# A change to a kernel

A Trainium2 kernel in Tile. Each change is traced through the code before it is run; then its result is given, and at the end why.

## The reference

~~~python
import jax, jax.numpy as jnp
from jax import lax
import numpy as np
D_MODEL = 2048
BATCH = 1
SEQ = 512
DEPTH = 1
DEC_BATCH = 8
DEC_SEQ = 4
PAST_LEN = 4096
PAGE_SIZE = 128
D_MIX = D_MODEL
W_A = D_MIX // 2
W_B = D_MIX - W_A
HGRN_EXPAND = 128
H_A = W_A // HGRN_EXPAND
DK = HGRN_EXPAND
DV = W_A // H_A
CONV_W = 3
N_META = 16
CHUNK = 64
EPS = 1e-6
F_FLOOR = 1e-30
SPLITS = (W_A, W_A, W_A, W_A, W_B, W_B, W_B, W_B)
D_IN = sum(SPLITS)
kernel_name = "hymba_hgrn2_shortconv_decode_step"
def rmsnorm(x, w):
    xf = x.astype(jnp.float32)
    y = xf * lax.rsqrt(jnp.mean(xf * xf, axis=-1, keepdims=True) + EPS)
    return (y * w.astype(jnp.float32)).astype(x.dtype)
def hgrn_chunk(S, inp):
    q, k, g, v = inp
    L = q.shape[1]
    G = jnp.cumsum(g, axis=1)
    causal = jnp.tril(jnp.ones((L, L), dtype=bool))[None, :, :, None, None]
    diff = G[:, :, None] - G[:, None, :]
    decay = jnp.where(causal, jnp.exp(jnp.minimum(diff, 0.0)), 0.0)
    A = jnp.sum(q[:, :, None] * k[:, None] * decay, axis=-1)
    o = (jnp.einsum('btsh,bshv->bthv', A, v)
         + jnp.einsum('bthk,bhkv->bthv', q * jnp.exp(G), S))
    G_last = G[:, -1]
    S_new = (jnp.exp(G_last)[..., None] * S
             + jnp.einsum('bshk,bshv->bhkv', k * jnp.exp(G_last[:, None] - G), v))
    return S_new, o
def hgrn_prompt(q, k, g, v):
    Bn = q.shape[0]
    S0 = jnp.zeros((Bn, H_A, DK, DV), jnp.float32)
    S, o_meta = hgrn_chunk(S0, (q[:, :N_META], k[:, :N_META], g[:, :N_META], v[:, :N_META]))
    def to_chunks(a):
        r = a[:, N_META:]
        n = r.shape[1] // CHUNK
        return r.reshape(Bn, n, CHUNK, *r.shape[2:]).swapaxes(0, 1)
    S, o_rest = lax.scan(hgrn_chunk, S, (to_chunks(q), to_chunks(k), to_chunks(g), to_chunks(v)))
    o_rest = o_rest.swapaxes(0, 1).reshape(Bn, -1, H_A, DV)
    return jnp.concatenate([o_meta, o_rest], axis=1), S
def short_conv(u, buf, w):
    T = u.shape[1]
    pad = jnp.concatenate([buf.astype(u.dtype), u], axis=1)
    y = sum(w[j] * pad[:, j:j + T] for j in range(CONV_W))
    return y, pad[:, -(CONV_W - 1):]
def mixer_layer(h, l, S0, buf, prompt, w_in, conv_w, lb_param, hgrn_norm_w, w_out,
                pre_norm_w, post_norm_w):
    Bn, T, _ = h.shape
    hn = rmsnorm(h, pre_norm_w[l])
    proj = jnp.einsum('btd,de->bte', hn, w_in[l]).astype(jnp.float32)
    q, fz, i, za, bg, cg, xt, zb = jnp.split(proj, list(np.cumsum(SPLITS)[:-1]), axis=-1)
    lb_w = jax.nn.softmax(lb_param.astype(jnp.float32), axis=0)
    lb_all = jnp.cumsum(lb_w, axis=0) - lb_w[0]
    lb = lb_all[l].reshape(H_A, DK)
    fz = fz.reshape(Bn, T, H_A, DK)
    f = lb + (1.0 - lb) * jax.nn.sigmoid(fz)
    log_f = jnp.log(jnp.maximum(f, F_FLOOR))
    k = (1.0 - lb) * jax.nn.sigmoid(-fz)
    q = q.reshape(Bn, T, H_A, DK)
    v = i.reshape(Bn, T, H_A, DV)
    if prompt:
        o, S = hgrn_prompt(q, k, log_f, v)
    else:
        S, o = hgrn_chunk(S0.astype(jnp.float32), (q, k, log_f, v))
    o = rmsnorm(o, hgrn_norm_w[l]).reshape(Bn, T, W_A) * jax.nn.silu(za)
    if prompt:
        buf = jnp.zeros((Bn, CONV_W - 1, W_B), jnp.float32)
    c, new_buf = short_conv(cg * xt, buf, conv_w[l].astype(jnp.float32))
    yb = bg * c * jax.nn.silu(zb)
    mix = jnp.einsum('bte,ed->btd', jnp.concatenate([o, yb], axis=-1).astype(h.dtype), w_out[l])
    h = h + rmsnorm(mix, post_norm_w[l])
    return h, S, new_buf
def setup_inputs(seed: int = 0) -> dict:
    key = jax.random.key(seed)
    ks = jax.random.split(key, 12)
    f32 = jnp.float32
    return {
        "x_prompt": jax.random.normal(ks[0], (BATCH, SEQ, D_MODEL), f32),
        "x_sample": jax.random.normal(ks[1], (DEC_BATCH, DEC_SEQ, D_MODEL), f32),
        "state_hgrn": 0.5 * jax.random.normal(ks[2], (DEPTH, DEC_BATCH, H_A, DK, DV), f32),
        "state_conv": jax.random.normal(ks[3], (DEPTH, DEC_BATCH, CONV_W - 1, W_B), f32),
        "meta_tokens": jax.random.normal(ks[4], (N_META, D_MODEL), f32),
        "w_in": jax.random.normal(ks[5], (DEPTH, D_MODEL, D_IN), f32) * D_MODEL ** -0.5,
        "conv_w": jax.random.normal(ks[6], (DEPTH, CONV_W, W_B), f32) * CONV_W ** -0.5,
        "lb_param": 0.5 * jax.random.normal(ks[7], (DEPTH, H_A * DK), f32),
        "hgrn_norm_w": 1.0 + 0.02 * jax.random.normal(ks[8], (DEPTH, DV), f32),
        "w_out": jax.random.normal(ks[9], (DEPTH, D_MIX, D_MODEL), f32) * D_MIX ** -0.5,
        "pre_norm_w": 1.0 + 0.02 * jax.random.normal(ks[10], (DEPTH, D_MODEL), f32),
        "post_norm_w": 1.0 + 0.02 * jax.random.normal(ks[11], (DEPTH, D_MODEL), f32),
    }
def reference(x_prompt, x_sample, state_hgrn, state_conv, meta_tokens, w_in, conv_w, lb_param,
              hgrn_norm_w, w_out, pre_norm_w, post_norm_w):
    Bp = x_prompt.shape[0]
    meta = jnp.broadcast_to(meta_tokens[None].astype(x_prompt.dtype), (Bp, N_META, D_MODEL))
    hp = jnp.concatenate([meta, x_prompt], axis=1)
    hs = x_sample
    Sp_list, bp_list, Ss_list, bs_list = [], [], [], []
    for l in range(DEPTH):
        hp, Sp, bp = mixer_layer(hp, l, None, None, True, w_in, conv_w, lb_param, hgrn_norm_w,
                                 w_out, pre_norm_w, post_norm_w)
        hs, Ss, bs = mixer_layer(hs, l, state_hgrn[l], state_conv[l], False, w_in, conv_w,
                                 lb_param, hgrn_norm_w, w_out, pre_norm_w, post_norm_w)
        Sp_list.append(Sp.astype(x_prompt.dtype))
        bp_list.append(bp.astype(x_prompt.dtype))
        Ss_list.append(Ss.astype(state_hgrn.dtype))
        bs_list.append(bs.astype(state_conv.dtype))
    y_prompt = hp[:, N_META:]
    y_sample = hs
    new_hgrn_prompt = jnp.stack(Sp_list)
    new_conv_prompt = jnp.stack(bp_list)
    new_hgrn_sample = jnp.stack(Ss_list)
    new_conv_sample = jnp.stack(bs_list)
    return (y_prompt, y_sample, new_hgrn_prompt, new_conv_prompt, new_hgrn_sample, new_conv_sample)
_drawn_inputs = setup_inputs
def setup_inputs(seed=0):
    import zlib
    import numpy as np
    out = dict(_drawn_inputs(seed))
    spreads = {}
    factors = {}
    for name, (base, spread) in spreads.items():
        noise = np.random.default_rng([zlib.crc32(name.encode()), seed]).standard_normal(out[name].shape)
        drawn = base * np.exp(spread * noise) if base else spread * noise
        out[name] = __import__('jax').numpy.asarray(drawn.astype(out[name].dtype))
    for name, factor in factors.items():
        out[name] = (out[name] * factor).astype(out[name].dtype)
    return out
~~~

## The kernel

This version passes the check below.

~~~python
from contextlib import ExitStack
import concourse.bass as bass
import concourse.tile as tile
from concourse import mybir
from concourse.masks import make_identity
from concourse._compat import with_exitstack
F32 = mybir.dt.float32
F32R = mybir.dt.float32r
I32 = mybir.dt.int32
U8 = mybir.dt.uint8
AF = mybir.ActivationFunctionType
ALU = mybir.AluOpType
PSUM = bass.MemoryType.PSUM
P = 128
D = 2048
KT = D // P
SEQ = 512
NM = 16
NB = 8
TS = 4
NS = NB * TS
H = 8
LS = NM
L0 = NM + NS
TOK = NM + NS + SEQ
NOUT = NS + SEQ
HALF = L0 + SEQ // 2
W = SEQ // 2
MS = SEQ
EPS = 1e-6
FLOOR = 1e-30
KC = 8
LEVELS = (1, 2, 4, 8, 16, 32, 64)
KI = (0, 2, 1, 3)
QI = (2, 0, 3, 1)
EARLY = 7
class _InOrder:
    def __init__(self, tc, eng):
        self.tc, self.eng = tc, eng
    def __getattr__(self, name):
        op = getattr(self.eng, name)
        return lambda *a, **k: self.tc.keep_in_program_order(op(*a, **k))
@with_exitstack
def hymba_kernel(
    ctx: ExitStack,
    tc: tile.TileContext,
    x_prompt, x_sample, state_hgrn, state_conv, meta_tokens, w_in, conv_w, lb_param,
    hgrn_norm_w, w_out, pre_norm_w, post_norm_w, masks, bmask,
    y_prompt, y_sample, ns_hgrn_p, ns_conv_p, ns_hgrn_s, ns_conv_s,
):
    nc = tc.nc
    V, A, G, T = (_InOrder(tc, e) for e in (nc.vector, nc.scalar, nc.gpsimd, nc.tensor))
    const = ctx.enter_context(tc.tile_pool(name="const", bufs=1))
    wpool = ctx.enter_context(tc.tile_pool(name="wpool", bufs=1))
    mixp = ctx.enter_context(tc.tile_pool(name="mixp", bufs=1))
    ps_mm = ctx.enter_context(tc.tile_pool(name="ps_mm", bufs=3, space=PSUM))
    mid = ExitStack()
    ps_lv = mid.enter_context(tc.tile_pool(name="ps_lv", bufs=2, space=PSUM))
    ps_o = mid.enter_context(tc.tile_pool(name="ps_o", bufs=1, space=PSUM))
    ps_tr = mid.enter_context(tc.tile_pool(name="ps_tr", bufs=2, space=PSUM))
    xin = ExitStack()
    xpool = xin.enter_context(tc.tile_pool(name="xpool", bufs=1, side="right"))
    xh = xpool.tile([P, KT, TOK], F32R, name="xh")
    xl = xpool.tile([P, KT, TOK], F32R, name="xl")
    mixf = mixp.tile([P, KT, NOUT], F32, name="mixf")
    flat = mixf.rearrange("p e t -> p (e t)")
    pre = ExitStack()
    xr = pre.enter_context(tc.tile_pool(name="xr", bufs=1))
    XT = [(0, 96), (96, 200), (200, HALF), (HALF, HALF + P), (HALF + P, TOK)]
    xraw = [xr.tile([b - a, D], F32, name=f"xraw{i}") for i, (a, b) in enumerate(XT)]
    def load_x(i):
        a, b = XT[i]
        if i == 0:
            nc.sync.dma_start(xraw[0][L0:b], x_prompt[0, 0:b - L0])
            nc.sync.dma_start(wpr, pre_norm_w[0].rearrange("(r c) -> r c", c=P))
            nc.sync.dma_start(xraw[0][0:NM], meta_tokens)
            nc.sync.dma_start(xraw[0][LS:L0], x_sample.rearrange("b t d -> (b t) d"))
        else:
            nc.sync.dma_start(xraw[i], x_prompt[0, a - L0:b - L0])
    wts = {}
    raws = {}
    w2d = w_in[0]
    cols = [g * 1024 + i * P for i in range(H) for g in (1, 0, 2, 3, 5, 6, 4, 7)]
    nld = npr = 0
    def wide(t):
        return t.rearrange("p (k two) e -> p k (two e)", two=2)
    def load_to(n):
        nonlocal nld
        while nld < min(n, len(cols) + KT):
            i = nld
            nld += 1
            raws[i] = []
            for kc in range(KT // KC):
                raw = wpool.tile([P, KC, P], F32, name=f"raw_{i}_{kc}", tag="raw", bufs=4)
                if i < len(cols):
                    to, c0 = raw, cols[i]
                    src = w2d[kc * KC * P:(kc + 1) * KC * P, c0:c0 + P]
                else:
                    to = wide(raw)
                    dp, c = divmod((i - len(cols)) * 2 + kc, 4)
                    src = w_out[0][c * SEQ:(c + 1) * SEQ, dp * W:(dp + 1) * W]
                nc.sync.dma_start(to, src.rearrange("(k p) e -> p k e", p=P))
                raws[i].append(raw)
    def prep_chunk(i, kc, sub):
        raw = raws[i][kc]
        wh = wpool.tile([P, KC, P], F32R, name=f"wh_{i}_{kc}", tag="wh", bufs=4)
        wl = wpool.tile([P, KC, P], F32R, name=f"wl_{i}_{kc}", tag="wl", bufs=4)
        A.copy(wh, raw)
        sub.tensor_tensor(wl, raw, wh.bitcast(F32), op=ALU.subtract)
        wts.setdefault(i, []).append((wh, wl))
    def prep_to(n):
        nonlocal npr
        load_to(n)
        while npr < min(n, len(cols) + KT):
            for kc in range(KT // KC):
                prep_chunk(npr, kc, V)
            raws.pop(npr)
            npr += 1
    ident = const.tile([P, P], F32, name="ident")
    make_identity(nc, ident)
    epst = const.tile([P, 1], F32, name="epst")
    V.memset(epst, EPS)
    mask = const.tile([P, 8, W], U8, name="mask")
    bm = const.tile([3 * NS, NB], F32, name="bm")
    cst = const.tile([P, 8, 18], F32, name="cst")
    lbp = xr.tile([8, P], F32, name="lbp")
    wpr = xr.tile([16, P], F32, name="wpr")
    rest = const.tile([32, P], F32, name="rest")
    V.memset(rest, 0.0)
    load_x(0)
    load_x(1)
    load_x(2)
    load_to(1)
    load_to(2)
    load_x(3)
    load_x(4)
    nc.sync.dma_start(lbp, lb_param[0].rearrange("(r c) -> r c", c=P))
    nc.sync.dma_start(rest[0:24], conv_w[0].rearrange("j (r c) -> (j r) c", c=P))
    nc.sync.dma_start(rest[24:25], hgrn_norm_w)
    scr = flat[0:NB * 2, 3 * D:3 * D + 1024]
    nc.sync.dma_start(scr, state_conv[0].rearrange("b j c -> (b j) c"))
    maskf = flat[:, 2 * D:2 * D + 1024].rearrange("p (l c) -> p l c", c=P)
    nc.sync.dma_start(maskf, masks)
    nc.sync.dma_start(bm, bmask)
    par = const.tile([P, P], F32, name="par")
    wpre = par[:, 0:16]
    lb = par[:, 32:40]
    oml = par[:, 40:48]
    hnw = par[:, 88:89]
    A.activation(par[:, 127:128], epst, AF.Sqrt)
    warm = ps_mm.tile([P, SEQ], F32, name="warm", tag="mm")
    def keep_busy(n):
        for _ in range(n):
            T.matmul(warm[:, 0:P], ident, ident, start=True, stop=True)
    keep_busy(8)
    pt = ps_o.tile([P, SEQ], F32, name="pt_pre", tag="o")
    def cw(j, c):
        return par[:, 64 + j * 8 + c:64 + j * 8 + c + 1]
    def rsq(s, ss, n, p, scale):
        z = const.tile([P, 4], F32, name="rsq_z", tag="rsq_z", bufs=3)[:p, 0:n]
        u = const.tile([P, 4], F32, name="rsq_u", tag="rsq_u", bufs=3)[:p, 0:n]
        A.activation(s, ss, AF.Sqrt, bias=epst[0:p], scale=scale)
        V.tensor_scalar(z, ss, -0.5 * scale, -0.5 * EPS, op0=ALU.mult, op1=ALU.add)
        V.reciprocal(s, s)
        V.tensor_tensor(u, s, s, op=ALU.mult)
        V.tensor_tensor(u, u, z, op=ALU.mult)
        V.scalar_tensor_tensor(s, u, 1.5, s, op0=ALU.add, op1=ALU.mult)
    ssp = const.tile([P, 2, 5], F32, name="ssp")
    rst = const.tile([P, 5], F32, name="rst")
    ones = xpool.tile([P, P], F32, name="ones")
    rB = xpool.tile([P, TOK], F32, name="rB")
    r2B = xpool.tile([P, TOK], F32, name="r2B")
    V.memset(ones, 1.0)
    V.memset(ssp, 1.0)
    junk, junk2 = flat[:, 0:D // 2], flat[:, D:D + D // 2]
    def norm_x(i):
        n = XT[i][1] - XT[i][0]
        x = xraw[i]
        A.activation(junk[:n], x[:, 0:D // 2], AF.Square, accum_out=ssp[:n, 0, i:i + 1])
        V.scalar_tensor_tensor(junk2[:n], x[:, D // 2:D], 1.0, x[:, D // 2:D], op0=ALU.mult,
                               op1=ALU.mult, accum_out=ssp[:n, 1, i:i + 1])
    def scales(tiles):
        c0, c1 = XT[tiles[0]][0], XT[tiles[-1]][1]
        n = max(XT[i][1] - XT[i][0] for i in tiles)
        sl = slice(tiles[0], tiles[-1] + 1)
        ss, r = ssp[:n, 0, sl], rst[:n, sl]
        V.tensor_tensor(ss, ss, ssp[:n, 1, sl], op=ALU.add)
        rsq(r, ss, len(tiles), n, 1.0 / D)
        dgs = []
        for i in tiles:
            n = XT[i][1] - XT[i][0]
            dg = xr.tile([n, n], F32, name=f"dg{i}")
            V.tensor_scalar(dg, ident[0:n, 0:n], rst[:n, i:i + 1], None, op0=ALU.mult)
            dgs.append(dg)
        pr = ps_o.tile([P, SEQ], F32, name=f"pr{tiles[0]}", tag="o")
        def spread_():
            for i, dg in zip(tiles, dgs):
                a, b = XT[i]
                T.matmul(pr[:, a - c0:b - c0], ones[0:b - a], dg, start=True, stop=True)
            A.activation(rB[:, c0:c1], pr[:, 0:c1 - c0], AF.Copy)
            A.activation(r2B[:, c0:c1], pr[:, 0:c1 - c0], AF.Square)
        return spread_
    def turn_x(tiles, k):
        c0, c1 = XT[tiles[0]][0], XT[tiles[-1]][1]
        pool, tag = ((ps_tr, "tr"), (ps_lv, "lv"))[k % 2]
        pt = pool.tile([P, SEQ], F32, name=f"xt{tiles[0]}_{k}", tag=tag)[:, 0:c1 - c0]
        for i in tiles:
            a, b = XT[i]
            T.transpose(pt[:, a - c0:b - c0], xraw[i][:, k * P:(k + 1) * P], ident[0:b - a, 0:b - a])
        A.activation(xh[:, k, c0:c1], pt, AF.Identity, scale=wpre[:, k:k + 1])
        V.scalar_tensor_tensor(xl[:, k, c0:c1], pt, wpre[:, k:k + 1], xh[:, k, c0:c1].bitcast(F32),
                               op0=ALU.mult, op1=ALU.subtract)
    side = {"gen": None, "every": 0, "n": 0}
    def start(gen, every):
        side.update(gen=gen, every=every, n=0)
    def tick():
        side["n"] += 1
        if side["gen"] is not None and side["n"] % side["every"] == 0:
            if next(side["gen"], 0) == 0:
                side["gen"] = None
    def mmtile(n, lo, hf, pool=ps_mm, tag="mm"):
        c0, c1 = ((lo, HALF), (HALF, TOK))[hf]
        return pool.tile([P, SEQ], F32, name=f"mm{n}_{hf}", tag=tag)[:, 0:c1 - c0], c0, c1
    def mmk(n, out, k):
        o, c0, c1 = out
        wh, wl = (t[:, k % KC, :] for t in wts[n][k // KC])
        T.matmul(o, wh, xh[:, k, c0:c1], start=(k == 0), stop=False)
        T.matmul(o, wh, xl[:, k, c0:c1], start=False, stop=False)
        T.matmul(o, wl, xh[:, k, c0:c1], start=False, stop=(k == KT - 1))
    def projh(n, lo, hf):
        out = mmtile(n, lo, hf)
        for k in range(KT):
            mmk(n, out, k)
            tick()
        if hf:
            wts.pop(n)
        return out[0]
    def pieces(hf, o, lo, q_order=False):
        e, od = (W, 0) if q_order else (0, W)
        base = HALF if hf else lo
        def part(c, n, off, rev):
            return o[:, c - base:c - base + n], rB[:, c:c + n], off, rev
        if hf == 0:
            return part(lo, L0 - lo, MS, 0), part(L0, P, e, 0), part(L0 + P, P, od, 1)
        return part(HALF, P, e + P, 0), part(HALF + P, P, od + P, 1)
    def dst(t, off, n, rev):
        r = t[:, off:off + n]
        return r[:, ::-1] if rev else r
    T.transpose(pt[:, 0:16], wpr, ident[0:16, 0:16])
    V.tensor_copy(wpre, pt[:, 0:16])
    norm_x(0)
    keep_busy(0)
    KA = 7
    for k in range(KA):
        turn_x((0, 1), k)
    for k in range(KA):
        turn_x((2,), k)
    prep_chunk(0, 0, V)
    f0 = mmtile(0, 0, 0)
    mm_done = 0
    for k in range(KA, KT):
        turn_x((0, 1, 2), k)
        if k == 9:
            prep_chunk(0, 1, G)
        if k == 13:
            prep_chunk(1, 0, G)
        if k >= KA + 3:
            mmk(0, f0, mm_done)
            mm_done += 1
    prep_chunk(1, 1, V)
    norm_x(1)
    norm_x(2)
    npr = 2
    for k in range(mm_done, KT):
        mmk(0, f0, k)
    q0 = mmtile(1, LS, 0)
    spread_ = scales((0, 1, 2))
    for k in range(KT):
        if k == 11:
            spread_()
        if k >= 9:
            turn_x((3, 4), k - 9)
        mmk(1, q0, k)
        if k == 2:
            norm_x(3)
    f1 = mmtile(0, 0, 1)
    for k in range(KT):
        mmk(0, f1, k)
        if k + 7 < KT:
            turn_x((3, 4), k + 7)
        if k == 10:
            norm_x(4)
    spread_ = scales((3, 4))
    q1 = mmtile(1, LS, 1, ps_lv, "lv")
    for k in range(KT):
        mmk(1, q1, k)
        if k == 11:
            spread_()
    del wts[0], wts[1]
    pt = ps_tr.tile([P, SEQ], F32, name="pt_lb", tag="tr")
    T.transpose(pt[:, 32:40], lbp, ident[0:8, 0:8])
    V.tensor_copy(lb, pt[:, 32:40])
    lbm = const.tile([P, 8], F32, name="lbm")
    lbe = const.tile([P, 8], F32, name="lbe")
    V.tensor_tensor(lbm, lb, lb, op=ALU.max)
    V.tensor_tensor(lbm, lb, lbm, op=ALU.subtract)
    A.activation(lbe, lbm, AF.Sigmoid)
    A.activation(lbm, lbm, AF.Sigmoid, scale=-1.0)
    V.reciprocal(lbm, lbm)
    V.tensor_tensor(lbe, lbe, lbm, op=ALU.mult)
    V.reciprocal(lbm, lbe)
    V.tensor_tensor(lbe, lbe, lbm, op=ALU.mult)
    V.tensor_tensor(lb, lbe, lbe, op=ALU.subtract)
    V.tensor_scalar(oml, lb, -1.0, 1.0, op0=ALU.mult, op1=ALU.add)
    V, A, G, T = nc.vector, nc.scalar, nc.gpsimd, nc.tensor
    V.tensor_copy(mask[:, :, 0:P], maskf)
    V.tensor_copy(mask[:, :, P:W], maskf)
    cbuf = const.tile([P, 8, 16], F32, name="cbuf")
    def small_rest():
        pt = ps_o.tile([P, SEQ], F32, name="pt_rest", tag="o")
        T.transpose(pt[:, 0:32], rest, ident[0:32, 0:32])
        V.tensor_copy(par[:, 64:96], pt[:, 0:32])
        for c in range(8):
            T.transpose(pt[:, 128 + c * 16:144 + c * 16], scr[:, c * P:(c + 1) * P], ident[0:16, 0:16])
        V.tensor_copy(cbuf.rearrange("p c r -> p (c r)"), pt[:, 128:256])
    first = {(0, 0): f0[0], (1, 0): q0[0], (0, 1): f1[0], (1, 1): q1[0]}
    pre.close()
    convp = xin.enter_context(tc.tile_pool(name="convp", bufs=1, side="right"))
    att = ExitStack()
    work = att.enter_context(tc.tile_pool(name="work", bufs=1))
    a_t = work.tile([P, 2 * W + P], F32, name="a_t")
    as_t = work.tile([NS, NS], F32, name="as_t")
    q_m = work.tile([P, NB * 36], F32, name="q_m")
    ssq = work.tile([P, 5], F32, name="ssq")
    for t in (a_t, as_t, q_m):
        G.memset(t, 0.0)
    G.memset(ssq, 1.0)
    def tl(name, n, bufs=1, p=P, dt=F32, pool=None):
        return (pool or work).tile([p, n], dt, name=name, tag=name, bufs=bufs)
    def pairs(t, m):
        return (t[:, 0:2 * (m + W)].rearrange("p (two s) -> p two s", two=2)[:, :, 0:W]
                .rearrange("p two (n q) -> p n two q", q=2 * m)[:, :, :, 0:m])
    def halves(t, m):
        return t.rearrange("p (n two m) -> p n two m", two=2, m=m)
    def spread(t, n, m):
        return t.rearrange("p two (n o) -> p n two o", o=1).to_broadcast([P, n, 2, m])
    def head(h, n0):
        f = tl("f", 640)
        kb = tl("kb", 640)
        prep_to(n0 + 2)
        for hf in range(2):
            o = first[n0, hf] if (n0, hf) in first else projh(n0, 0, hf)
            for src, r, off, rev in pieces(hf, o, 0):
                V.tensor_tensor(dst(f, off, src.shape[-1], rev), src, r, op=ALU.mult)
        fu, ku = f[:, 0:TOK], kb[:, 0:TOK]
        A.activation(ku, fu, AF.Sigmoid, scale=-1.0)
        A.activation(fu, fu, AF.Sigmoid)
        V.tensor_scalar(fu, fu, oml[:, h:h + 1], lb[:, h:h + 1], op0=ALU.mult, op1=ALU.add)
        V.tensor_scalar(fu, fu, FLOOR, None, op0=ALU.max)
        V.tensor_scalar(ku, ku, oml[:, h:h + 1], None, op0=ALU.mult)
        prep_to(n0 + 3)
        q = tl("q", 640)
        for hf in range(2):
            o = first[n0 + 1, hf] if (n0 + 1, hf) in first else projh(n0 + 1, LS, hf)
            for src, r, off, rev in pieces(hf, o, LS, True):
                V.tensor_tensor(dst(q, off, src.shape[-1], rev), src, r, op=ALU.mult)
        prep_to(n0 + 4)
        if h == 0:
            small_rest()
        vt = tl("vt", 624)
        for hf in range(2):
            o = projh(n0 + 2, 0, hf)
            for src, r, off, rev in pieces(hf, o, 0):
                V.tensor_tensor(dst(vt, off, src.shape[-1], rev), src, r, op=ALU.mult)
        A.copy(
            vt[:, MS + L0:624].rearrange("p (r t) -> p r t", r=2),
            vt[:, MS + NM:MS + L0].rearrange("p (o t) -> p o t", o=1).to_broadcast([P, 2, NS]),
        )
        g = tl("g", NOUT)
        start(attend(h, f, kb, q, vt, g), 6 if h == H - 1 else 8)
        prep_to(n0 + 5)
        for hf in range(2):
            o = projh(n0 + 3, LS, hf)
            c = slice(0, HALF - LS) if hf == 0 else slice(HALF - LS, NOUT)
            zs = tl("zs", HALF - LS, bufs=2, pool=convp)[:, 0:o.shape[-1]]
            V.tensor_tensor(g[:, c], o, rB[:, c.start + LS:c.stop + LS], op=ALU.mult)
            A.activation(zs, g[:, c], AF.Sigmoid)
            V.tensor_tensor(g[:, c], g[:, c], zs, op=ALU.mult)
    def attend(h, f, kb, q, vt, g):
        s0 = work.tile([P, NB, P], F32, name="s0", tag="s0", bufs=1)
        nc.gpsimd.dma_start(s0, state_hgrn[0, :, h].rearrange("b k v -> k b v"))
        vps = ps_tr.tile([P, SEQ], F32, name="vps", tag="tr")
        for j in range(4):
            T.transpose(vps[:, j * P:(j + 1) * P], vt[:, j * P:(j + 1) * P], ident)
        v = tl("v", SEQ)
        A.copy(v, vps)
        yield
        vps2 = ps_tr.tile([P, SEQ], F32, name="vps2", tag="tr")
        T.transpose(vps2[0:NM, 0:P], vt[:, MS:MS + NM], ident)
        T.transpose(vps2[0:3 * NS, P:2 * P], vt[:, MS + NM:624], ident)
        vm = tl("vm", P, p=NM)
        vs = tl("vs", P, p=NS)
        vh = tl("vh", P, p=3 * NS, dt=F32R)
        A.copy(vm, vps2[0:NM, 0:P])
        A.copy(vs, vps2[0:NS, P:2 * P])
        A.copy(vh, vps2[0:3 * NS, P:2 * P])
        V.tensor_tensor(vh[NS:2 * NS], vps2[NS:2 * NS, P:2 * P], vh[NS:2 * NS].bitcast(F32),
                        op=ALU.subtract)
        vbd = tl("vbd", NB * P, p=3 * NS, dt=F32R)
        V.tensor_tensor(
            vbd.rearrange("p (b v) -> p b v", b=NB),
            vh.bitcast(F32).rearrange("p (o v) -> p o v", o=1).to_broadcast([3 * NS, NB, P]),
            bm.rearrange("p (b o) -> p b o", o=1).to_broadcast([3 * NS, NB, P]), op=ALU.mult,
        )
        def level_s(li, m):
            pss = ps_tr.tile([P, SEQ], F32, name="lvs", tag="tr")[0:NS, 0:NS]
            T.matmul(pss, kb[:, MS + NM:MS + L0], q[:, MS:MS + NS], start=True, stop=True)
            mk = mask[0:NS, li, 0:NS]
            if m:
                V.copy_predicated(halves(as_t, m)[:, :, 1, :], halves(mk, m)[:, :, 1, :],
                                  halves(pss, m)[:, :, 1, :])
            else:
                V.copy_predicated(as_t, mk, pss)
        yield
        ps = ps_lv.tile([P, SEQ], F32, name="lv0", tag="lv")
        for r in range(4):
            kr = (r + 2) % 4
            T.matmul(ps[:, r * P:(r + 1) * P], kb[:, kr * P:(kr + 1) * P], q[:, r * P:(r + 1) * P],
                     start=True, stop=True)
        V.copy_predicated(
            a_t[:, 0:SEQ].rearrange("p (r c) -> p r c", c=P),
            mask[:, 0, 0:P].rearrange("p (o c) -> p o c", o=1).to_broadcast([P, 4, P]),
            ps.rearrange("p (r c) -> p r c", c=P),
        )
        level_s(0, 0)
        V.tensor_tensor(
            q[:, 0:SEQ].rearrange("p (h c) -> p h c", h=2), q[:, 0:SEQ].rearrange("p (h c) -> p h c", h=2),
            f[:, 0:SEQ].rearrange("p (h c) -> p h c", h=2)[:, ::-1, :], op=ALU.mult,
        )
        V.tensor_tensor(q[:, MS:MS + NS], q[:, MS:MS + NS], f[:, MS + NM:MS + L0], op=ALU.mult)
        kbs = tl("kbs", 3 * NS)
        p4 = None
        pm = f
        for li, m in enumerate(LEVELS):
            n = W // (2 * m)
            kc = tl("kc", W, bufs=2)
            A.copy(halves(kc, m), pairs(kb, m))
            yield
            ps = ps_lv.tile([P, SEQ], F32, name="lv", tag="lv")
            for j in range(2):
                T.matmul(ps[:, j * P:(j + 1) * P], kc[:, j * P:(j + 1) * P],
                         pairs(q, m)[:, j * n // 2:(j + 1) * n // 2], start=True, stop=True)
            V.copy_predicated(pairs(a_t, m), halves(mask[:, li + 1, :], m), halves(ps[:, 0:W], m))
            if m <= 2:
                level_s(li + 1, m)
            w = W // m
            pk = pm[:, 1:1 + 2 * (w - 1)].rearrange("p (two s) -> p two s", two=2)[:, :, ::2]
            pq = pm[:, 0:2 * (w + 1)].rearrange("p (two s) -> p two s", two=2)[:, ::-1, 0:w:2]
            V.tensor_tensor(pairs(kb, m), pairs(kb, m), spread(pk, n, m), op=ALU.mult)
            V.tensor_tensor(pairs(q, m), pairs(q, m), spread(pq, n, m), op=ALU.mult)
            if m <= 8:
                e = MS + (L0 if m <= 2 else NM)
                kv = halves(kb[:, MS:e], m)[:, :, 0, :]
                pv = pm[:, MS // m:e // m].rearrange("p (n two) -> p n two", two=2)
                V.tensor_tensor(kv, kv, pv[:, :, 1:2].to_broadcast([P, (e - MS) // (2 * m), m]), op=ALU.mult)
            if m <= 2:
                qv = halves(q[:, MS:MS + NS], m)[:, :, 1, :]
                pv = pm[:, (MS + NM) // m:(MS + L0) // m].rearrange("p (n two) -> p n two", two=2)
                V.tensor_tensor(qv, qv, pv[:, :, 0:1].to_broadcast([P, NS // (2 * m), m]), op=ALU.mult)
            end = {1: TOK, 2: TOK, 4: MS + NM}.get(m, MS)
            pn = tl(f"p{2 * m}", end // (2 * m) + 2)
            V.tensor_tensor(pn[:, 0:end // (2 * m)], pm[:, 0:end // m:2], pm[:, 1:end // m:2], op=ALU.mult)
            if 2 * m == TS:
                V.tensor_copy(
                    kbs.rearrange("p (r t) -> p r t", r=3),
                    kb[:, MS + NM:MS + L0].rearrange("p (o t) -> p o t", o=1).to_broadcast([P, 3, NS]),
                )
                V.tensor_copy(
                    q_m.rearrange("p (b s) -> p b s", s=36)[:, :, 0:TS],
                    q[:, MS:MS + NS].rearrange("p (b t) -> p b t", t=TS),
                )
                p4 = pn[:, (MS + NM) // TS:(MS + L0) // TS]
            pm = pn
        p128 = pm
        yield
        kps = ps_tr.tile([P, SEQ], F32, name="kps", tag="tr")
        for j in range(4):
            T.transpose(kps[:, j * P:(j + 1) * P], kb[:, j * P:(j + 1) * P], ident)
        kt = work.tile([P, 624], F32, name="kt", tag="vt")[:, 0:SEQ]
        A.copy(kt, kps)
        kps2 = ps_tr.tile([P, SEQ], F32, name="kps2", tag="tr")
        T.transpose(kps2[0:NM, 0:P], kb[:, MS:MS + NM], ident)
        T.transpose(kps2[0:3 * NS, P:2 * P], kbs, ident)
        ktm = tl("ktm", P, p=NM)
        kh = tl("kh", P, p=3 * NS, dt=F32R)
        A.copy(ktm, kps2[0:NM, 0:P])
        A.copy(kh, kps2[0:3 * NS, P:2 * P])
        V.tensor_tensor(kh[2 * NS:3 * NS], kps2[2 * NS:3 * NS, P:2 * P],
                        kh[2 * NS:3 * NS].bitcast(F32), op=ALU.subtract)
        st = work.tile([P, 5, P], F32, name="st", tag="st", bufs=1)
        yield
        dm = ps_tr.tile([P, SEQ], F32, name="dm", tag="tr")
        T.matmul(dm[:, 0:P], ktm, vm, start=True, stop=True)
        V.tensor_copy(st[:, 0, :], dm[:, 0:P])
        ds = ps_tr.tile([P, SEQ], F32, name="ds", tag="tr")
        for j in range(4):
            c = slice(j * P, (j + 1) * P)
            T.matmul(ds[:, c], kt[:, c], v[:, c], start=True, stop=True)
        for j in range(4):
            i = KI[j]
            V.scalar_tensor_tensor(st[:, j + 1, :], st[:, j, :], p128[:, i:i + 1],
                                   ds[:, i * P:(i + 1) * P], op0=ALU.mult, op1=ALU.add)
        nc.gpsimd.dma_start(ns_hgrn_p[0, 0, h], st[:, 4, :])
        yield
        po = ps_o.tile([P, SEQ], F32, name="po", tag="o")
        for j in range(4):
            c = slice(j * P, (j + 1) * P)
            cq = slice(QI[j] * P, (QI[j] + 1) * P)
            T.matmul(po[:, c], a_t[:, cq], v[:, KI[j] * P:(KI[j] + 1) * P], start=True, stop=False)
            T.matmul(po[:, c], q[:, cq], st[:, j, :], start=False, stop=True)
        sq = tl("f", 640)
        A.activation(sq[:, 0:SEQ], po, AF.Square)
        yield
        pso = ps_tr.tile([P, SEQ], F32, name="pso", tag="tr")
        po_s = pso[0:NS, 0:P]
        T.matmul(po_s, as_t, vs, start=True, stop=False)
        for b in range(NB):
            T.matmul(po_s, q_m[:, b * NS:(b + 1) * NS], s0[:, b, :], start=False, stop=(b == NB - 1))
        A.activation(sq[0:NS, SEQ:640], po_s, AF.Square)
        V.tensor_reduce(ssq[:, 0:4], sq[:, 0:SEQ].rearrange("p (j v) -> p j v", v=P),
                        axis=mybir.AxisListType.X, op=ALU.add)
        V.tensor_reduce(ssq[0:NS, 4:5], sq[0:NS, SEQ:640], axis=mybir.AxisListType.X, op=ALU.add)
        z, u, r = tl("rz", 5), tl("ru", 5), tl("rr", 5)
        V.tensor_scalar(z, ssq, 1.0 / P, EPS, op0=ALU.mult, op1=ALU.add)
        V.tensor_scalar(u.bitcast(I32), z.bitcast(I32), 1, None, op0=ALU.logical_shift_right)
        V.tensor_scalar(r.bitcast(I32), u.bitcast(I32), -1.0, float(0x5F3759DF), op0=ALU.mult, op1=ALU.add)
        for _ in range(3):
            V.tensor_tensor(u, r, r, op=ALU.mult)
            V.scalar_tensor_tensor(u, u, -0.5, z, op0=ALU.mult, op1=ALU.mult)
            V.scalar_tensor_tensor(r, u, 1.5, r, op0=ALU.add, op1=ALU.mult)
        V.tensor_tensor(
            sq[:, 0:SEQ].rearrange("p (j v) -> p j v", v=P), po.rearrange("p (j v) -> p j v", v=P),
            r[:, 0:4].rearrange("p (j o) -> p j o", o=1).to_broadcast([P, 4, P]), op=ALU.mult,
        )
        V.tensor_scalar(sq[0:NS, SEQ:640], po_s, r[0:NS, 4:5], None, op0=ALU.mult)
        V.tensor_tensor(s0, s0, p4.rearrange("p (b o) -> p b o", o=1).to_broadcast([P, NB, P]),
                        op=ALU.mult)
        for i in range(2):
            yield
            dss = ps_tr.tile([P, SEQ], F32, name="dss", tag="tr")
            T.matmul(dss, kh, vbd[:, i * SEQ:(i + 1) * SEQ], start=True, stop=True)
            V.tensor_tensor(s0[:, 4 * i:4 * i + 4, :], s0[:, 4 * i:4 * i + 4, :],
                            dss.rearrange("p (b v) -> p b v", v=P), op=ALU.add)
        nc.gpsimd.dma_start(ns_hgrn_s[0, :, h].rearrange("b k v -> k b v"), s0)
        yield
        yield
        mps = ps_tr.tile([P, SEQ], F32, name="mps", tag="tr")
        for j in range(4):
            T.transpose(mps[:, j * P:(j + 1) * P], sq[:, j * P:(j + 1) * P], ident)
        def quad(t):
            return t.rearrange("p (j two c) -> p j two c", two=2, c=P)
        for two in range(2):
            src = quad(mps)[:, :, two, ::-1] if two else quad(mps)[:, :, two, :]
            V.scalar_tensor_tensor(quad(mixf[:, h, NS:NOUT])[:, :, two, :], src, hnw,
                                   quad(g[:, NS:NOUT])[:, :, two, :], op0=ALU.mult, op1=ALU.mult)
        yield
        mps2 = ps_tr.tile([P, SEQ], F32, name="mps2", tag="tr")
        T.transpose(mps2[:, 0:NS], sq[0:NS, SEQ:640], ident[0:NS, 0:NS])
        V.scalar_tensor_tensor(mixf[:, h, 0:NS], mps2[:, 0:NS], hnw, g[:, 0:NS],
                               op0=ALU.mult, op1=ALU.mult)
    def conv(c, n0):
        lo = NM - 2
        prep_to(n0 + 2)
        cs = tl("cs", TOK - lo, pool=convp)
        for hf in range(2):
            o = projh(n0, lo, hf)
            c0 = hf * (HALF - lo)
            c1 = c0 + o.shape[-1]
            V.tensor_tensor(cs[:, c0:c1], o, r2B[:, c0 + lo:c1 + lo], op=ALU.mult)
        prep_to(n0 + 3)
        u = tl("u", SEQ + 2, pool=convp)
        us = convp.tile([P, NB, 6], F32, name="us", tag="us", bufs=1)
        V.tensor_copy(us[:, :, 0:2], cbuf[:, c, :].rearrange("p (b j) -> p b j", j=2))
        for hf in range(2):
            o = projh(n0 + 1, lo, hf)
            if hf == 0:
                V.tensor_tensor(u[:, 0:2], o[:, 0:2], cs[:, 0:2], op=ALU.mult)
                V.tensor_tensor(
                    us[:, :, 2:6], o[:, 2:2 + NS].rearrange("p (b t) -> p b t", t=TS),
                    cs[:, 2:2 + NS].rearrange("p (b t) -> p b t", t=TS), op=ALU.mult,
                )
                V.tensor_tensor(u[:, 2:2 + W], o[:, 2 + NS:], cs[:, 2 + NS:HALF - lo], op=ALU.mult)
            else:
                V.tensor_tensor(u[:, 2 + W:], o, cs[:, HALF - lo:], op=ALU.mult)
        y = tl("y", NOUT, pool=convp)
        yp = y[:, NS:NOUT]
        ysm = y[:, 0:NS].rearrange("p (b t) -> p b t", t=TS)
        for j in range(3):
            src = u[:, j:j + SEQ]
            ssrc = us[:, :, j:j + TS]
            if j == 0:
                V.tensor_scalar(yp, src, cw(j, c), None, op0=ALU.mult)
                V.tensor_scalar(ysm, ssrc, cw(j, c), None, op0=ALU.mult)
            else:
                V.scalar_tensor_tensor(yp, src, cw(j, c), yp, op0=ALU.mult, op1=ALU.add)
                V.scalar_tensor_tensor(ysm, ssrc, cw(j, c), ysm, op0=ALU.mult, op1=ALU.add)
        V.tensor_copy(cst[:, c, 0:2], u[:, SEQ:SEQ + 2])
        V.tensor_copy(cst[:, c, 2:18].rearrange("p (b j) -> p b j", j=2), us[:, :, 4:6])
        sls = (slice(0, HALF - LS), slice(HALF - LS, NOUT))
        V.tensor_tensor(y, y, rB[:, LS:TOK], op=ALU.mult)
        prep_to(n0 + 4)
        for hf in range(2):
            o = projh(n0 + 2, LS, hf)
            V.tensor_tensor(y[:, sls[hf]], o, y[:, sls[hf]], op=ALU.mult)
        prep_to(n0 + 5)
        gz = convp.tile([P, TOK - lo], F32, name="gz", tag="cs")
        for hf in range(2):
            o = projh(n0 + 3, LS, hf)
            zs = tl("zs", HALF - LS, bufs=2, pool=convp)[:, 0:o.shape[-1]]
            V.tensor_tensor(gz[:, sls[hf]], o, rB[:, sls[hf].start + LS:sls[hf].stop + LS], op=ALU.mult)
            A.activation(zs, gz[:, sls[hf]], AF.Sigmoid)
            V.tensor_tensor(gz[:, sls[hf]], gz[:, sls[hf]], zs, op=ALU.mult)
            V.tensor_tensor(mixf[:, 8 + c, sls[hf]], y[:, sls[hf]], gz[:, sls[hf]], op=ALU.mult)
    for i in range(H):
        head(i, 8 * i)
        conv(i, 8 * i + 4)
        assert side["gen"] is None
    att.close()
    mid.close()
    ps_x = ctx.enter_context(tc.tile_pool(name="ps_x", bufs=4, space=PSUM))
    ps_y = ctx.enter_context(tc.tile_pool(name="ps_y", bufs=1, space=PSUM))
    opa = ctx.enter_context(tc.tile_pool(name="opa", bufs=1))
    mh = [opa.tile([P, NOUT], F32R, name=f"mh{e}") for e in range(EARLY)]
    ml = [opa.tile([P, NOUT], F32R, name=f"ml{e}") for e in range(EARLY)]
    def split(e):
        A.copy(mh[e], mixf[:, e, :])
        V.tensor_tensor(ml[e], mixf[:, e, :], mh[e].bitcast(F32), op=ALU.subtract)
    for e in range(EARLY):
        split(e)
    xin.close()
    op = ctx.enter_context(tc.tile_pool(name="op", bufs=1, side="right"))
    mh += [op.tile([P, NOUT], F32R, name=f"mh{e}") for e in range(EARLY, KT)]
    ml += [op.tile([P, NOUT], F32R, name=f"ml{e}") for e in range(EARLY, KT)]
    for e in range(EARLY, KT):
        split(e)
    cso = op.tile([18, SEQ], F32, name="cso", tag="wpo", bufs=2)
    cso2 = op.tile([18, SEQ], F32, name="cso2", tag="wpo", bufs=2)
    def conv_state(i, t):
        pc = ps_y.tile([P, SEQ], F32, name="pc", tag="y")
        for c in range(4):
            T.transpose(pc[0:18, c * P:(c + 1) * P], cst[:, 4 * i + c, :], ident)
        A.copy(t, pc[0:18, :])
        cc = slice(i * SEQ, (i + 1) * SEQ)
        nc.gpsimd.dma_start(ns_conv_p[0, 0, :, cc], t[0:2])
        nc.gpsimd.dma_start(ns_conv_s[0, :, :, cc].rearrange("b j c -> (b j) c"), t[2:18])
    yts = op.tile([NS, D], F32, name="yts")
    RT = [(0, NS, yts)] + [(NS + i * P, NS + (i + 1) * P, flat[:, i * D:(i + 1) * D]) for i in range(4)]
    ROWS_A = (1, 2, 0)
    SA = NS + W
    ND = D // W
    acc = op.tile([P, 5, ND], F32, name="acc")
    V.memset(acc, 0.0)
    fin = op.tile([P, 4, 5], F32, name="fin")
    xs_ = {}
    def load_res(i):
        a, b, _ = RT[i]
        t = op.tile([P, D], F32, name="xres", tag="xres", bufs=4)[0:b - a]
        nc.gpsimd.dma_start(t, x_prompt[0, a - NS:b - NS])
        xs_[i] = t
    n0 = len(cols)
    yTs = []
    wpos = {}
    later = [(conv_state, 0, cso)]
    def load_wpo(g):
        wpo = op.tile([P, SEQ], F32, name="wpo", tag="wpo", bufs=2)
        nc.gpsimd.dma_start(wpo, post_norm_w[:, g * SEQ:(g + 1) * SEQ].to_broadcast([P, SEQ]))
        wpos[g] = wpo
    def steps(dp, c, late):
        for k in range(4):
            wh, wl = wts[n0 + 2 * dp + c // 2][c % 2]
            yield 4 * c + k, wide(wh)[:, k, :], wide(wl)[:, k, :]
            if later and (k == 3 and late or dp == ND - 1 and k % 2 == 1 and late):
                fn, *args = later.pop(0)
                fn(*args)
    def feat(o, dp, c, d):
        s_ = slice(d * P, (d + 1) * P)
        for e, wh, wl in steps(dp, c, d):
            T.matmul(o, wh[:, s_], mh[e][:, 0:SA], start=(e == 0), stop=False)
            T.matmul(o, wh[:, s_], ml[e][:, 0:SA], start=False, stop=False)
            T.matmul(o, wl[:, s_], mh[e][:, 0:SA], start=False, stop=(e == KT - 1))
    def toks(o, dp, c, t):
        s_ = slice(SA + t * P, SA + (t + 1) * P)
        for e, wh, wl in steps(dp, c, True):
            T.matmul(o, mh[e][:, s_], wh, start=(e == 0), stop=False)
            T.matmul(o, mh[e][:, s_], wl, start=False, stop=False)
            T.matmul(o, ml[e][:, s_], wh, start=False, stop=(e == KT - 1))
    def take_feat(o):
        yT = op.tile([P, SA], F32, name="yT", tag="yT", bufs=4)
        A.copy(yT, o)
        yTs.append(yT)
    def take(o, dp, i):
        n = RT[i][1] - RT[i][0]
        ys = RT[i][2][:, dp * W:(dp + 1) * W]
        jk = op.tile([P, W], F32, name="jk", tag="jk", bufs=2)
        A.activation(jk[0:n], o, AF.Square, accum_out=acc[0:n, i, dp:dp + 1])
        if dp == ND - 1:
            scale_of(i)
        V.tensor_tensor(ys, o, wpos[dp // 2][0:n, dp % 2 * W:dp % 2 * W + W], op=ALU.mult)
    def turn_y(i, dp, ts, where=(ps_y, "y")):
        a, b, yt = RT[i]
        n = b - a
        pt = where[0].tile([P, SEQ], F32, name="yps", tag=where[1])[0:n, 0:W]
        for k, yT in enumerate(ts):
            T.transpose(pt[:, k * P:(k + 1) * P], yT[:, a:b], ident)
        take(pt, dp, i)
        if dp == ND - 1:
            if i == 0:
                finish_a()
    def turn(dp, *where):
        ts = list(yTs)
        yTs.clear()
        later.extend((turn_y, i, dp, ts, *where) for i in ROWS_A)
    def dst_y(i):
        a, b, _ = RT[i]
        return y_sample.rearrange("b t d -> (b t) d") if i == 0 else y_prompt[0, a - NS:b - NS]
    xs0 = []
    def load_res0():
        for c in (0, D // 2):
            t = wpool.tile([P, KC, P], F32, name="xres0", tag="raw", bufs=4).rearrange("p k e -> p (k e)")[0:NS]
            nc.gpsimd.dma_start(t, x_sample.rearrange("b t d -> (b t) d")[:, c:c + D // 2])
            xs0.append(t)
    def most():
        V.tensor_reduce(fin[:, 0, :], acc[:, :, 0:ND - 1], axis=mybir.AxisListType.X, op=ALU.add)
        V.tensor_scalar(fin[:, 0, :], fin[:, 0, :], 1.0 / D, EPS, op0=ALU.mult, op1=ALU.add)
        V.tensor_scalar(fin[:, 1, :], fin[:, 0, :], -0.5, None, op0=ALU.mult)
        A.activation(fin[:, 2, 0:1], epst, AF.Sqrt)
    CUTS = {
        1: ((0, 512, False), (512, 1024, False), (1024, D, False)),
        2: ((0, 512, True), (512, 1024, True), (1024, 1536, True), (1536, D, True)),
        0: ((0, 1024, False), (1024, D, False)),
        3: ((0, 704, False), (1408, D, True), (704, 1408, False)),
        4: ((0, 384, False), (1408, D, True), (384, 896, False), (896, 1408, False)),
    }
    ORD = (0, 2, 1), (0, 2, 1, 3)
    def scale_of(i):
        n = RT[i][1] - RT[i][0]
        last = acc[0:n, i, ND - 1:ND]
        part, zp, r, z = (fin[0:n, j, i:i + 1] for j in range(4))
        A.activation(r, last, AF.Sqrt, bias=part, scale=1.0 / D)
        V.tensor_scalar(z, last, -0.5 / D, zp, op0=ALU.mult, op1=ALU.add)
        V.reciprocal(r, r)
        V.scalar_tensor_tensor(z, r, z, r, op0=ALU.mult, op1=ALU.mult)
        V.scalar_tensor_tensor(r, z, 1.5, r, op0=ALU.add, op1=ALU.mult)
    def add(i, j):
        c0, c1, both = CUTS[i][j]
        c = slice(c0, c1)
        yt, r = RT[i][2][:, c], fin[0:RT[i][1] - RT[i][0], 2, i:i + 1]
        x = xs_[i][:, c] if i else xs0[c0 // 1024]
        if both:
            A.activation(yt, yt, AF.Copy, scale=r)
            G.tensor_tensor(yt, yt, x, op=ALU.add)
        else:
            V.scalar_tensor_tensor(yt, yt, r, x, op0=ALU.mult, op1=ALU.add)
    def store(i, j, q=nc.sync):
        c = slice(*CUTS[i][j][0:2])
        q.dma_start(dst_y(i)[:, c], RT[i][2][:, c])
    def finish_a():
        order = ((1, 0), (2, 0), (1, 1), (2, 1), (1, 2), (2, 2), (0, 0), (2, 3), (0, 1))
        for ij in order:
            add(*ij)
        for ij in STORES:
            store(*ij)
    STORES = ((1, 0), (1, 1), (2, 0), (1, 2), (2, 1), (0, 0), (2, 2), (0, 1), (2, 3))
    for dp in range(ND):
        if dp % 2 == 0:
            load_wpo(dp // 2)
        oo = []
        for j in range(4 * dp, 4 * dp + 4):
            pool, tag = ((ps_mm, "mm"), (ps_x, "x"))[j % 7 >= 3]
            oo.append(pool.tile([P, SEQ], F32, name="omm", tag=tag))
        fs = [o[:, 0:SA] for o in oo[0:2]]
        ts = [o[:, 0:W] for o in oo[2:4]]
        if dp < ND - 1:
            for c in range(4):
                if c % 2 == 0:
                    prep_to(n0 + 2 * dp + c // 2 + 2)
                for d in range(2):
                    feat(fs[d], dp, c, d)
                    if c == 3:
                        take_feat(fs[d])
                for t in range(2):
                    toks(ts[t], dp, c, t)
                    if c == 3:
                        take(ts[t], dp, 3 + t)
                if c % 2:
                    wts.pop(n0 + 2 * dp + c // 2)
        else:
            prep_to(n0 + KT)
            later.append((most,))
            for d in range(2):
                for c in range(4):
                    feat(fs[d], dp, c, d)
                    if d == 0 and c == 0:
                        load_res0()
                        for i in (2, 1, 3, 4):
                            load_res(i)
                take_feat(fs[d])
            turn(dp, (ps_x, "x"))
            for t in range(2):
                for c in range(4):
                    toks(ts[t], dp, c, t)
                take(ts[t], dp, 3 + t)
                for j in range(len(CUTS[3 + t])):
                    add(3 + t, j)
                for j in range(len(CUTS[3 + t])):
                    store(3 + t, ORD[t][j], nc.scalar if t and CUTS[4][ORD[t][j]][2] else nc.sync)
            continue
        turn(dp)
        if dp == 0:
            later.append((conv_state, 1, cso2))
_INS = ['x_prompt', 'x_sample', 'state_hgrn', 'state_conv', 'meta_tokens', 'w_in', 'conv_w',
        'lb_param', 'hgrn_norm_w', 'w_out', 'pre_norm_w', 'post_norm_w']
_OUTS = [((1, 512, 2048), 'float32'), ((8, 4, 2048), 'float32'), ((1, 1, 8, 128, 128), 'float32'),
         ((1, 1, 2, 1024), 'float32'), ((1, 8, 8, 128, 128), 'float32'), ((1, 8, 2, 1024), 'float32')]
def _constants():
    import numpy as np
    t = np.arange(P)
    m = np.zeros((P, 8, P), np.float32)
    m[:, 0] = np.eye(P, dtype=np.float32)
    for i, w in enumerate(LEVELS):
        ok = (t[:, None] // (2 * w) == t[None, :] // (2 * w)) & (t[:, None] // w != t[None, :] // w)
        m[:, i + 1] = ok
    b = (np.arange(3 * NS)[:, None] % NS // TS == np.arange(NB)[None, :]).astype(np.float32)
    return m, b
def kernel(**inputs):
    import numpy as _np
    import concourse.bacc as _bacc
    import concourse.tile as _tile
    from concourse import mybir as _mybir
    from concourse.bass_utils import run_bass_kernel_spmd as _run
    nc = _bacc.Bacc("TRN2", target_bir_lowering=False, num_devices=1)
    arrays, args = {}, []
    given = [(n, _np.ascontiguousarray(inputs[n])) for n in _INS]
    given += list(zip(("masks", "bmask"), _constants()))
    for name, a in given:
        arrays[f"in_{name}_dram"] = a
        args.append(nc.dram_tensor(f"in_{name}_dram", a.shape, _mybir.dt.from_np(a.dtype), kind="ExternalInput").ap())
    for i, (shape, dtype) in enumerate(_OUTS):
        dt = _mybir.dt.from_np(_np.dtype(dtype))
        args.append(nc.dram_tensor(f"out_{i}_dram", shape, dt, kind="ExternalOutput").ap())
    with _tile.TileContext(nc) as tc:
        hymba_kernel(tc, *args)
    r = _run(nc, [arrays], core_ids=[0])
    return tuple(r.results[0][f"out_{i}_dram"] for i in range(len(_OUTS)))
~~~

## The check

Each version is built for the chip and then run in the instruction-level simulator with its race detector on. The run must end, and the outputs must be finite and agree with the reference within bounds. A version can fail by a data race, a semaphore race, a deadlock, NaN or inf, wrong values, a read of memory that it has not written, or a refusal by the build. The simulator fills memory that was never written with NaN and refuses most reads of bytes that still belong to an earlier tile. Tile gives a tile its slot at its first write; tiles of one tag take their slots in the order in which the code first writes them, while other ready work may be reordered; a deadlock over slots is found when the kernel is built.

## Change 1, to the kernel above

~~~diff
--- before.py
+++ after.py
@@ -170,7 +170,9 @@
     ones = xpool.tile([P, P], F32, name="ones")
     rB = xpool.tile([P, TOK], F32, name="rB")
     r2B = xpool.tile([P, TOK], F32, name="r2B")
+    ones_r = xpool.tile([P, P], F32R, name="ones_r")
     V.memset(ones, 1.0)
+    V.tensor_copy(ones_r, ones)
     V.memset(ssp, 1.0)
     junk, junk2 = flat[:, 0:D // 2], flat[:, D:D + D // 2]
     def norm_x(i):
@@ -406,12 +408,18 @@
         A.copy(vh, vps2[0:3 * NS, P:2 * P])
         V.tensor_tensor(vh[NS:2 * NS], vps2[NS:2 * NS, P:2 * P], vh[NS:2 * NS].bitcast(F32),
                         op=ALU.subtract)
-        vbd = tl("vbd", NB * P, p=3 * NS, dt=F32R)
-        V.tensor_tensor(
-            vbd.rearrange("p (b v) -> p b v", b=NB),
-            vh.bitcast(F32).rearrange("p (o v) -> p o v", o=1).to_broadcast([3 * NS, NB, P]),
-            bm.rearrange("p (b o) -> p b o", o=1).to_broadcast([3 * NS, NB, P]), op=ALU.mult,
-        )
+        def sums(a, b, n, two, tag):
+            pd = work.tile([P, n], F32, name="pd", tag=tag, bufs=2 if tag == "kc" else 1)
+            hl = tl("vbd", NB * P, dt=F32R)
+            hi, lo = hl[:, 0:n], hl[:, n:2 * n]
+            V.tensor_tensor(two(pd), a, b, op=ALU.mult)
+            A.copy(hi, pd)
+            V.tensor_tensor(lo, pd, hi.bitcast(F32), op=ALU.subtract)
+            yield
+            ps = ps_lv.tile([P, SEQ], F32, name="lv0", tag="lv")
+            T.matmul(ps[:, 0:n], ones_r, hi, start=True, stop=False)
+            T.matmul(ps[:, 0:n], ones_r, lo, start=False, stop=True)
+            return ps
         def level_s(li, m):
             pss = ps_tr.tile([P, SEQ], F32, name="lvs", tag="tr")[0:NS, 0:NS]
             T.matmul(pss, kb[:, MS + NM:MS + L0], q[:, MS:MS + NS], start=True, stop=True)
@@ -421,12 +429,9 @@
                                   halves(pss, m)[:, :, 1, :])
             else:
                 V.copy_predicated(as_t, mk, pss)
-        yield
-        ps = ps_lv.tile([P, SEQ], F32, name="lv0", tag="lv")
-        for r in range(4):
-            kr = (r + 2) % 4
-            T.matmul(ps[:, r * P:(r + 1) * P], kb[:, kr * P:(kr + 1) * P], q[:, r * P:(r + 1) * P],
-                     start=True, stop=True)
+        def swap(t):
+            return t[:, 0:SEQ].rearrange("p (h c) -> p h c", h=2)
+        ps = yield from sums(swap(kb)[:, ::-1, :], swap(q), SEQ, swap, "vt")
         V.copy_predicated(
             a_t[:, 0:SEQ].rearrange("p (r c) -> p r c", c=P),
             mask[:, 0, 0:P].rearrange("p (o c) -> p o c", o=1).to_broadcast([P, 4, P]),
@@ -443,13 +448,16 @@
         pm = f
         for li, m in enumerate(LEVELS):
             n = W // (2 * m)
-            kc = tl("kc", W, bufs=2)
-            A.copy(halves(kc, m), pairs(kb, m))
-            yield
-            ps = ps_lv.tile([P, SEQ], F32, name="lv", tag="lv")
-            for j in range(2):
-                T.matmul(ps[:, j * P:(j + 1) * P], kc[:, j * P:(j + 1) * P],
-                         pairs(q, m)[:, j * n // 2:(j + 1) * n // 2], start=True, stop=True)
+            if m == 1:
+                ps = yield from sums(pairs(kb, 1), pairs(q, 1), W, lambda t: halves(t, 1), "kc")
+            else:
+                kc = tl("kc", W, bufs=2)
+                A.copy(halves(kc, m), pairs(kb, m))
+                yield
+                ps = ps_lv.tile([P, SEQ], F32, name="lv", tag="lv")
+                for j in range(2):
+                    T.matmul(ps[:, j * P:(j + 1) * P], kc[:, j * P:(j + 1) * P],
+                             pairs(q, m)[:, j * n // 2:(j + 1) * n // 2], start=True, stop=True)
             V.copy_predicated(pairs(a_t, m), halves(mask[:, li + 1, :], m), halves(ps[:, 0:W], m))
             if m <= 2:
                 level_s(li + 1, m)
@@ -545,6 +553,12 @@
         V.tensor_scalar(sq[0:NS, SEQ:640], po_s, r[0:NS, 4:5], None, op0=ALU.mult)
         V.tensor_tensor(s0, s0, p4.rearrange("p (b o) -> p b o", o=1).to_broadcast([P, NB, P]),
                         op=ALU.mult)
+        vbd = tl("vbd", NB * P, dt=F32R)[0:3 * NS]
+        V.tensor_tensor(
+            vbd.rearrange("p (b v) -> p b v", b=NB),
+            vh.bitcast(F32).rearrange("p (o v) -> p o v", o=1).to_broadcast([3 * NS, NB, P]),
+            bm.rearrange("p (b o) -> p b o", o=1).to_broadcast([3 * NS, NB, P]), op=ALU.mult,
+        )
         for i in range(2):
             yield
             dss = ps_tr.tile([P, SEQ], F32, name="dss", tag="tr")
~~~

### Trace

1. Hunks in order.
- Hunk 1 adds `ones_r`, [P,P] F32R in `xpool` (512 bytes per partition), written by `V.tensor_copy(ones_r, ones)` after the memset of `ones`.
- Hunk 2 removes the early `vbd` and adds the generator `sums`. It uses `pd` (tag "vt" or "kc"), `hl` (tag "vbd", [P,1024] F32R) and a PSUM tile of tag "lv".
- Hunk 3 removes the four diagonal matmuls of level 0, adds `swap`, and takes `ps` from `sums` with n=512.
- Hunk 4 takes level m=1 through `sums` with n=256 and tag "kc"; levels 2 to 64 keep their matmuls.
- Hunk 5 builds `vbd` later, as the first 96 partitions of a [P,1024] tile, before the two `dss` matmuls.

2. Space. `ones_r` adds 512 bytes, so both peaks are added up in bytes, with each tile rounded to 32 bytes.
- const: 512+32+2048+32+576+512+512+192+64+32+64+512 = 5088.
- wpool: 3 tags × 4 × 4096 = 49152. mixf: 34816.
- xpool: 2×35840 + 512 + 2×2240 + 512 = 77184.
- xr: 5×8192 + 1024 + (384+416+416+512+512) = 44224.
- First phase: 210464. The limit is 224−16, about 208 KiB, so it fits by about 2,400.
- Second phase: convp is 2304+2208+2080+192+2176 = 8960. work is about 36480, where `vbd` was already 4096, `pd` at n=512 (2048) fits the 2496 of "vt", and `pd` at n=256 is the 1024 of "kc".
- Second-phase total: 5088+49152+34816+77184+8960+36480 = 211680, which fits by about 1,200.

3. Could the slots deadlock? Tag "vt" (one slot) is written in the order vt, pd, kt. The last readers of vt are the transposes into `vps` and `vps2`, which are traced before `pd` is written. `pd` is read by `A.copy(hi, pd)` and the subtract, both before kt. Tag "vbd" (one slot) holds hl of level 0, hl of level 1, then `vbd`. Each hl ends at its two matmuls, and `vbd` ends at the second `dss`. Tag "kc" has two slots and takes `pd`, then kc for m=2 and onward. No tile waits on a later tile of its own tag, so there is no cycle.

4. Does the generator still finish in time? Level 0 had one `yield` and `sums` has one; level 1 likewise. The count is unchanged, so `assert side["gen"] is None` is met as before. `yield from` passes None to `next`, and None is not equal to 0, so `tick` does not end the generator early.

5. Operand legality. `ones_r` and `hl` are written as F32R by VectorE and ScalarE, and the matmul has K=128, M=128, N=512, one 2 KiB bank. The Trainium skill's limit of 512 fp32 columns per output is met exactly. The group is `start=True` on hi, then `start=False, stop=True` on lo, over the same columns, so lo adds onto hi. All VectorE inputs in `sums` start at partition 0, so the skill's quadrant rule for two SBUF inputs does not bite. `ones_r` is in `xpool`, which closes with `xin`, after the loop over heads. Writers: `two(pd)` covers every column (2×256 for swap, 128×2×1 for halves), so no part of `pd` is unwritten.

6. Is level 0 the same sum? The old form was ps[s, rP+c] = Σ kb[:, krP+s]·q[:, rP+c] with kr=(r+2)%4, and `mask[:, 0]` is the identity, so only s=c is taken. The new form multiplies `swap(kb)[:, ::-1, :]` by `swap(q)`: columns 0..255 of q meet columns 256..511 of kb, and the reverse. For r=0, c=5 this is kb column 261 against q column 5, and the old form gives krP+5 = 261. For r=3, c=0 it is kb 128 against q 384, and the old kr=1 gives 128. Every row of `ps` holds the column sum, and the identity picks the right row. The hi/lo pair keeps the precision. Level 0 is equal.

7. Is level m=1 the same sum? `_constants` for w=1 sets ok where `t//2` agrees and `t//1` differs. So mask row s and column c are both in one pair and s≠c, that is s = c^1. The old code had kc column s at (n,two) packed as 2n+two, holding `pairs(kb, 1)`, and q column c packed the same way. The value taken at column c was therefore kb at pair slot c^1 against q at pair slot c.

8. Run by hand for c=1 (n=0, two=1). `pairs(t, 1)` views the first 514 columns as two rows of 257 and takes every second column: (n,0) is column 2n and (n,1) is column 257+2n. The old entry s=0, c=1 is kb column 0 against q column 257. The new entry is `pairs(kb, 1)` times `pairs(q, 1)` at (0,1), that is kb column 257 against q column 257. These are different columns.

9. Could the layout make them equal? In `pieces`, kb has `e, od = (0, W)`: even chunks lie forward from column 0 and odd chunks reversed from column 256. q has `q_order`, so even chunks start at 256 and odd chunks lie reversed from 0. kb column 0 is token 0 of chunk 0, q column 257 is token 1 of chunk 0: a key and the query after it. kb column 257 is reversed position 1 of chunk 1, token 126. So the new code pairs the query at token 1 of chunk 0 with a key from chunk 1, a later token. Middle trip n=64, two=0: q column 128 is token 127 of chunk 3. The right key is kb column 385, token 126 of chunk 3; the new code uses kb column 128, token 0 of chunk 2. Last trip n=127, two=1: q column 511 is token 127 of chunk 2; the right key is column 254, token 126 of chunk 2, but the new code takes column 511, reversed position 127, token 0 of chunk 3. Level 0 had `[:, ::-1, :]` for exactly this crossing; level 1 has no such reversal of `two`.

10. Does anything hide it? `V.copy_predicated(pairs(a_t, m), halves(mask[:, li + 1, :], m), ...)` writes these sums into `a_t` for m=1, and no later level writes those entries, since the masks of the levels are disjoint. `a_t` then enters `po` with weight v, and the norm and `mixf` carry it to `y_prompt`. Half of all prompt tokens get a wrong coefficient for their previous token, of ordinary size. All values stay finite.

11. The late `vbd`: `vh` is written once per head and still held, `bm` is loaded at the start, and `vbd` is written before the `dss` matmuls read it. `hl` has been consumed by then. The sample path, through `level_s`, keeps its own matmuls and is unaffected.

12. Weighing. Space, slots, operands and the moved `vbd` close. The unreversed pairing at m=1 is certain on every schedule and finite, so the forecast is that the run ends and `y_prompt` differs from the reference.

Verdict before the run: it gives wrong values (chance of passing: 3 in 100).

### Result

The version gave wrong values.

~~~text
output 0 (1, 512, 2048): relative error 1.449e-01 (under 2e-2 is asked for); farthest at (0, 45, 1105): -2.2966203689575195 for 0.03434237092733383
output 1 (8, 4, 2048): relative error 7.655e-07 (under 2e-2 is asked for); farthest at (0, 3, 1728): -0.8608177900314331 for -0.8608125448226929
output 2 (1, 1, 8, 128, 128): relative error 1.096e-06 (under 2e-2 is asked for); farthest at (0, 0, 7, 25, 18): 2.5124220848083496 for 2.5124330520629883
output 3 (1, 1, 2, 1024): relative error 6.919e-07 (under 2e-2 is asked for); farthest at (0, 0, 0, 336): -5.262928485870361 for -5.262933254241943
output 4 (1, 8, 8, 128, 128): relative error 6.046e-07 (under 2e-2 is asked for); farthest at (0, 5, 6, 116, 99): 0.3500993251800537 for 0.3500950038433075
output 5 (1, 8, 2, 1024): relative error 7.454e-07 (under 2e-2 is asked for); farthest at (0, 6, 1, 849): 8.202898979187012 for 8.20289134979248
~~~

## Trying a fix

Steps 8 and 9 already found it: level m=1 multiplies `pairs(kb, 1)` by `pairs(q, 1)` without crossing the `two` dimension. Only output 0 fails, with relative error 1.449e-01, as step 10 expects; outputs 1 to 5 are near 1e-6. The key operand has to be reversed in `two`.

~~~diff
--- before.py
+++ after.py
@@ -450,5 +450,5 @@
             n = W // (2 * m)
             if m == 1:
-                ps = yield from sums(pairs(kb, 1), pairs(q, 1), W, lambda t: halves(t, 1), "kc")
+                ps = yield from sums(pairs(kb, 1)[:, :, ::-1, :], pairs(q, 1), W, lambda t: halves(t, 1), "kc")
             else:
                 kc = tl("kc", W, bufs=2)
~~~

With the reversal, query column 257 meets key column 0, query 128 meets key 385 and query 511 meets key 254, the pairs that step 9 calls right. No tile, slot, yield or byte of space changes. The new risk is a VectorE operand with a negative step of 257 in a middle dimension; reversed views already occur at level 0 and in `pq`, so it is small. The other outputs should stay as they are. Chance of passing: 95 in 100.

The patched version passed the check.

The run bears out the cause: once the key's `two` dimension is crossed, all six outputs pass. The patch cures the arithmetic and adds no order. It gives up nothing: both `sums` calls, the split into `hi` and `lo` and the late `vbd` stay. Level 0 already crosses its operands, so no other place needs mending. The added hunks passed together, and none was tested alone; the patched version was not run on a chip.

## Why change 1 failed

The rule comes from the code: a column sum against ones makes every row of `ps` equal, so `mask` can no longer choose the key, and the operand order has to pair slot (n, two) of the queries with slot (n, 1-two) of the keys. Before the change the matmul formed every product of a block and the mask kept row s = c^1. A chip computing the uncrossed products would be wrong too (not run).

The trace in hindsight. Steps 7 to 9 decided it: the key required at slot c^1, then the columns recounted for n = 0, 64 and 127. Step 10's path through `a_t` to `y_prompt`, and half the prompt tokens, also holds.

One false detail is in step 11: "`vh` is written once per head". It is written twice, by `A.copy(vh, ...)` and then by the in-place subtract on `vh[NS:2 * NS]`. Both precede the late `vbd`, so that conclusion stands.

The byte totals of step 2 recount to the same sums. Both versions built and ran to the end, which settles the space and slot doubts. The small error of output 4, which `vbd` reaches through `dss` and `s0`, settles the values of the moved `vbd`.

To carry over. When a masked matmul is replaced by an elementwise product and a column sum, work out which row the mask kept for each column: an off-diagonal pick such as s = c^1 must be built into the operand's order, since all rows of the sum are equal.
